# A change to a kernel

A Trainium2 kernel in raw Bass. Each change is traced through the code before it is run; then its result is given, and at the end why.

## The inputs

From the reference program:

~~~python
D_MODEL = 1024
BATCH = 1
SEQ = 512
DEPTH = 1
GRID_W = 64
CTX_LEN = 256
ATTN_HEADS = 4
ATTN_QK_DIM = 64
ATTN_V_DIM = 2 * ATTN_QK_DIM
ATTN_WIDTH = ATTN_HEADS * ATTN_V_DIM
QKV_WIDTH = 3 * ATTN_WIDTH
AXIS_DIM = ATTN_QK_DIM // 2
ROPE_THETA = 10000.0
Q_BLOCK = 128
POOL_WIDTH = D_MODEL - ATTN_WIDTH
POOL_WINDOWS = (2, 4, 8, 16)
N_POOL_GROUPS = len(POOL_WINDOWS)
POOL_GROUP = POOL_WIDTH // N_POOL_GROUPS
IN_WIDTH = QKV_WIDTH + POOL_WIDTH
N_EXPERTS = 64
TOP_K = 8
N_GROUPS = 8
TOPK_GROUPS = 4
EXPERT_DIM = 256
SHARED_DIM = 256
ROUTED_SCALE = 2.5
EXPERT_BLOCK = 256
EPS = 1e-6
kernel_name = "hybrid_diffattn_pool_moe_dit_layer"
_drawn_inputs = setup_inputs
def setup_inputs(seed: int = 0) -> dict:
    key = jax.random.key(seed)
    ks = jax.random.split(key, 32)
    f32 = jnp.float32
    L, D, E, F, FS = DEPTH, D_MODEL, N_EXPERTS, EXPERT_DIM, SHARED_DIM
    def nrm(k, shape, scale=1.0):
        return jax.random.normal(k, shape, f32) * scale
    def gain(k, shape, s=0.05):
        return 1.0 + s * jax.random.normal(k, shape, f32)
    return {
        "x": nrm(ks[0], (BATCH, SEQ, D)),
        "c": nrm(ks[1], (BATCH, D)),
        "ctx": nrm(ks[2], (BATCH, CTX_LEN, D)),
        "c_ctx": nrm(ks[3], (D,)),
        "w_ada": nrm(ks[4], (L, D, 6 * D), D ** -0.5),
        "b_ada": nrm(ks[5], (L, 6 * D), 0.01),
        "g_pre_mix": gain(ks[6], (L, D)),
        "g_post_mix": gain(ks[7], (L, D)),
        "g_pre_ffn": gain(ks[8], (L, D)),
        "g_post_ffn": gain(ks[9], (L, D)),
        "w_in": nrm(ks[10], (L, D, IN_WIDTH), D ** -0.5),
        "lambda_q1": nrm(ks[11], (L, ATTN_QK_DIM), 0.1),
        "lambda_k1": nrm(ks[12], (L, ATTN_QK_DIM), 0.1),
        "lambda_q2": nrm(ks[13], (L, ATTN_QK_DIM), 0.1),
        "lambda_k2": nrm(ks[14], (L, ATTN_QK_DIM), 0.1),
        "g_subln": gain(ks[15], (L, ATTN_V_DIM)),
        "w_pool": nrm(ks[16], (L, N_POOL_GROUPS, POOL_GROUP, POOL_GROUP), POOL_GROUP ** -0.5),
        "b_pool": nrm(ks[17], (L, POOL_WIDTH), 0.01),
        "pool_scale": gain(ks[18], (L, POOL_WIDTH), 0.1),
        "w_out": nrm(ks[19], (L, D, D), D ** -0.5),
        "w_router": nrm(ks[20], (L, D, E), D ** -0.5),
        "router_bias": nrm(ks[21], (L, E), 0.01),
        "w_e_gate": nrm(ks[22], (L, E, D, F), D ** -0.5),
        "w_e_up": nrm(ks[23], (L, E, D, F), D ** -0.5),
        "w_e_down": nrm(ks[24], (L, E, F, D), F ** -0.5),
        "w_sh_gate": nrm(ks[25], (L, D, FS), D ** -0.5),
        "w_sh_up": nrm(ks[26], (L, D, FS), D ** -0.5),
        "w_sh_down": nrm(ks[27], (L, FS, D), FS ** -0.5),
    }
def setup_inputs(seed=0):
    import zlib
    import numpy as np
    out = dict(_drawn_inputs(seed))
    spreads = {}
    factors = {}
    for name, (base, spread) in spreads.items():
        noise = np.random.default_rng([zlib.crc32(name.encode()), seed]).standard_normal(out[name].shape)
        drawn = base * np.exp(spread * noise) if base else spread * noise
        out[name] = __import__('jax').numpy.asarray(drawn.astype(out[name].dtype))
    for name, factor in factors.items():
        out[name] = (out[name] * factor).astype(out[name].dtype)
    return out
~~~

## The kernel

This version passes the check below. Parts that the changes do not touch are left out, as marked.

~~~python
from contextlib import ExitStack
import concourse.bass as bass
import numpy as np
from concourse import mybir
F32 = mybir.dt.float32
F32R = mybir.dt.float32r
I32 = mybir.dt.int32
U32 = mybir.dt.uint32
ALU = mybir.AluOpType
ACT = mybir.ActivationFunctionType
AX = mybir.AxisListType.X
P = 128
D = 1024
KD = D // P
T = 512
NT = T // P
CTX = 256
NC_ = CTX // P
KEYS = CTX + T
NKEY = KEYS // P
HEADS = 4
E = 64
TOPK = 8
F = 256
FJ = F // P
GRID_W = 64
EPS = 1e-6
LAM_INIT = 0.2
SCALE = 64 ** -0.5
ROUTED_SCALE = 2.5
WINDOWS = (2, 4, 8, 16)
FAR = 8192.0
NE = E + 1
SUB = 64
MAXB = 128
CW = KD * F
EW = 3 * CW
IOTA = 128
MAGIC = 12582912.0
PAD = 8
TP = T + 2 * PAD
NB = 6
C_ID = 0
C_TRI = C_ID + P
C_ONE = C_TRI + P
C_IOTA = C_ONE + P
C_JLT = C_IOTA + IOTA
C_TOK = C_JLT + 64
C_U = C_TOK + NT
C_HALF = C_U + 1
C_LO = C_HALF + 1
C_FAC = C_LO + P
C_EPS = C_FAC + 64
C_QUART = C_EPS + 1
NCONST = C_QUART + 1
# ... lines 56 to 85 left out
def build(nc, a, hbuf, sums, out):
    with ExitStack() as ctx:
        def sb(name, shape, dt=F32):
            return ctx.enter_context(nc.sbuf_tensor(name, shape, dt))
        def sem(name):
            return ctx.enter_context(nc.semaphore(name))
        xres = sb("xres", [P, NT, D])
        cst = sb("cst", [P, NCONST])
        rows = sb("rows", [P, 4096])
        vec = sb("vec", [P, 192])
        lamtab = sb("lamtab", [P, 256])
        ntab = sb("ntab", [1, 1], I32)
        ltab = sb("ltab", [1, E], I32)
        slot_idx = sb("slot_idx", [P, 136], I32)
# ... lines 100 to 106 left out
        with ExitStack() as first:
            def sb1(name, shape, dt=F32):
                return first.enter_context(nc.sbuf_tensor(name, shape, dt))
# ... lines 110 to 114 left out
        with ExitStack() as second:
            def sb2(name, shape, dt=F32):
                return second.enter_context(nc.sbuf_tensor(name, shape, dt))
# ... lines 118 to 120 left out
        with ExitStack() as third:
            def sb3(name, shape, dt=F32):
                return third.enter_context(nc.sbuf_tensor(name, shape, dt))
            acc = sb3("acc", [P, 2, NT, D])
            fscr = sb3("fscr", [P, D])
        psum = ctx.enter_context(nc.psum_tensor("psum", [P, 4096], F32))
# ... lines 127 to 161 left out
        headT = actT[:, 2048:3072].rearrange("p (b h q) -> p b h q", b=2, h=HEADS)
        arow = rows[:, :].rearrange("p (r n) -> p r n", r=4)
        w_r = actT[:, 3072:3584].rearrange("p (k e) -> p k e", k=KD)
        kept = heads[:, 6144:7168]
# ... lines 166 to 186 left out
        slot_g = cst[:, C_TRI:C_TRI + 2 * 136].bitcast(I32)
        vraw = rows[:, 1024:1024 + MAXB]
        xT = rows[:, 0:1024].rearrange("p (b k q) -> p b k q", b=2, k=KD)
        ysb = rows[:, 1024:2048].rearrange("p (b n) -> p b n", b=2)
# ... lines 191 to 216 left out
        fssq = vec[:, 168:172]
        frst = vec[:, 172:176]
        btab = vec[:, 176:180]
        rsum = vec[:, 180:184]
# ... lines 221 to 244 left out
        s_hst = [sem(f"h_stored{i}") for i in range(2)]
        s_out = sem("out_stored")
        s_silc = sem("silu_c")
        s_sq = sem("tile_rms")
# ... lines 249 to 269 left out
        s_o = sem("attention_products")
        s_oe = sem("attention_evacuated")
        s_ors = sem("head_rms")
        s_on = sem("heads_normalised")
        s_oT = sem("heads_transposed")
        s_cat = sem("concat_ready")
        s_y = sem("out_projection")
        s_yk = sem("out_projection_kept")
        s_yrs = sem("y_rms")
        s_x1 = sem("x1_ready")
        s_hrs = sem("h_rms")
        s_h = sem("h_ready")
        s_htp = sem("h_transposed")
        s_hte0 = sem("hT_evacuated")
        s_lg = sem("router_logits")
        s_lge = sem("router_exponentials")
        s_sel = sem("selection")
        s_e8 = sem("experts_in_order")
        s_wq = sem("scores_of_selected")
        s_wkr = sem("weights_summed")
        s_slo = sem("places_in_block")
        s_pick = sem("place_onehots")
        s_sh_st = [sem(f"shared_rows_stored{i}") for i in range(NT)]
        s_rk = sem("ranks")
        s_bt = sem("block_columns")
        s_btr = sem("block_rows")
        s_tab = sem("block_table")
        s_gi = sem("gather_indices_set")
        s_si = sem("scatter_indices_set")
        s_clr = sem("first_blocks_cleared")
        s_ab = sem("slot_onehots")
        s_tm = sem("slot_table_products")
        s_idx = sem("slot_table_kept")
        s_cgu = sem("gate_up_copied")
        s_cdn = sem("down_copied")
        s_gt = [sem(f"gathered{i}") for i in range(2)]
        s_xte = sem("block_transposed")
        s_raw = sem("slot_tokens_kept")
        s_sel2 = sem("slot_tokens_by_quarter")
        s_gu = sem("gate_up")
        s_sil = sem("block_silu")
        s_hm = sem("hidden")
        s_ht = sem("hidden_transposed")
        s_hte = sem("hidden_evacuated")
        s_dn = sem("down")
        s_yev = sem("down_evacuated")
        s_scat = [sem(f"scattered{i}") for i in range(2)]
        s_routed = sem("all_scattered")
        s_zero = sem("zeros_ready")
        s_sum0 = sem("sums_cleared")
        s_yin = [[sem(f"sums{j}_loaded{i}") for j in range(2)] for i in range(NT)]
        s_comb = sem("sums_added")
        s_gain = sem("sums_times_gain")
        s_frs = sem("final_rms")
        s_fin = sem("final_ready")
        s_pgo = sem("pool_passed")
        s_ca = sem("act_order")
        s_cd = sem("dve_order")
        block = ctx.enter_context(nc.Block())
        NSMALL = 8
        UNITS = NT * HEADS
        OUT_POOL = [(j, n) for j in range(HEADS, KD) for n in range(2)]
        def kp(w, n):
            return w.rearrange("(p k) n -> p k n", k=n)
        @block.sync
        def _(sp):
            wada = kp(a["w_ada"][0], KD)
            sp.dma_start(ctx_in, a["ctx"].rearrange("b (c p) d -> p (b c) d", p=P)).then_inc(s_ctx, 16)
            sp.dma_start(xres[:], a["x"].rearrange("b (c p) d -> p (b c) d", p=P)).then_inc(s_x, 16)
            for i in range(4):
                sp.dma_start(wa[i], wada[:, 2 * i:2 * i + 2, 0:2 * D]).then_inc(s_wa[i], 16)
            win = kp(a["w_in"][0], KD)
            for i, c0 in enumerate((512, 0, 1536, 1024)):
                sp.dma_start(w_in[:, :, c0:c0 + 512], win[:, :, c0:c0 + 512]).then_inc(s_win[i], 16)
            sp.wait_ge(s_tp, NC_ + NT)
            sp.dma_start(wpool, a["w_pool"][0].rearrange("g c e -> c g e")).then_inc(s_wpool, 16)
            sp.wait_ge(s_pz, 1)
            sp.dma_start(part[0:1, :], a["b_ada"][0:1, 2 * D:6 * D]).then_inc(s_brow, 16)
            for k in range(KD):
                for i in range(2):
                    if k == 0:
                        sp.wait_ge(s_ad2, 1)
                    else:
                        sp.wait_ge(s_part[i], k)
                    sp.dma_start(wrow[i], wada[:, k, 2 * D + 2048 * i:2 * D + 2048 * i + 2048])\
                      .then_inc(s_wrow[i], 16)
            for i in range(2):
                sp.wait_ge(s_part[i], KD)
            for i, name in enumerate(("g_post_mix", "g_pre_ffn", "g_post_ffn")):
                sp.dma_start(grow[:, i, :], a[name].to_broadcast([P, D])).then_inc(s_grow, 16)
            sp.wait_ge(s_ip, 22)
            sp.dma_start(w_out, a["w_out"][0].rearrange("(j p) n -> p j n", p=P)).then_inc(s_wout, 16)
            sp.dma_start(w_r, kp(a["w_router"][0], KD)).then_inc(s_wr, 16)
            sp.dma_start(brow[:], a["router_bias"].to_broadcast([P, E])).then_inc(s_rb, 16)
            def load(n):
                if n == 0:
                    srcs = (a["w_sh_gate"][0].rearrange("(p k) f -> p (k f)", k=KD),
                            a["w_sh_up"][0].rearrange("(p k) f -> p (k f)", k=KD),
                            a["w_sh_down"][0].rearrange("(j p) n -> p j n", j=FJ))
                else:
                    srcs = (a["w_e_gate"][0, n - 1].rearrange("(p k) f -> p (k f)", k=KD),
                            a["w_e_up"][0, n - 1].rearrange("(p k) f -> p (k f)", k=KD),
                            a["w_e_down"][0, n - 1].rearrange("(j p) n -> p j n", j=FJ))
                for s, src in enumerate(srcs):
                    o = (n % NB) * EW + s * CW
                    dst = wring[:, o:o + CW]
                    if s == 2:
                        dst = dst.rearrange("p (j n) -> p j n", j=FJ)
                    sp.dma_start(dst, src).then_inc(s_wl[n % NB], 16)
            def arrived(n):
                sp.wait_ge(s_wl[n % NB], 48 * (n // NB + 1))
                sp.sem_inc(s_w, 1)
            sp.wait_ge(s_zero, 1)
            sp.dma_start(sums[1].rearrange("(p r) (h n) -> p (r h) n", p=P, h=2),
                         zeros.rearrange("p (a n) -> p a n", a=1).to_broadcast([P, 2 * NT, 512]))\
              .then_inc(s_sum0, 16)
            sp.wait_ge(s_adr, 8)
            sp.wait_ge(s_adre, 8)
            load(0)
            sp.wait_ge(s_sum0, 16)
            arrived(0)
            for t in range(NT):
                sp.wait_ge(s_h, t + 1)
                sp.dma_start(hbuf[t * P:(t + 1) * P, :], y1[:, t % 2, :]).then_inc(s_hst[t % 2], 16)
            sp.wait_ge(s_hrs, NT)
            load(1)
            load(2)
            for i in range(2):
                sp.wait_ge(s_hst[i], 16 * NT // 2)
            sp.wait_ge(s_htp, NT)
            load(3)
            sp.wait_ge(s_lg, NT)
            load(4)
            for n in range(1, 3):
                arrived(n)
            sp.wait_ge(s_tm, NT)
            load(5)
            for n in range(3, NB - 2):
                arrived(n)
            for n in range(NB, NE):
                arrived(n - 2)
                if n == NB:
                    sp.wait_ge(s_dn, NT)
                else:
                    if n == NB + 1:
                        sp.wait_ge(s_tab, 1)
                    sp.wait_ge(s_dn, sp.value_load(ltab[0:1, n - NB - 1:n - NB], min_val=NT + 2, max_val=MAXB + NT + 1))
                load(n)
            for n in range(NE - 2, NE):
                arrived(n)
            nb = sp.value_load(ntab[0:1, 0:1], min_val=E, max_val=MAXB - 1)
            pairs = (nb + 1) // 2
            n_scat = [sp.snap(pairs * 16 + 16), sp.snap(pairs * 16 + 32)]
            for i in range(2):
                sp.wait_ge(s_scat[i], n_scat[i])
                for t in range(NT):
                    sp.dma_start(acc[:, i, t, :], sums[i][t * P:(t + 1) * P, :]).then_inc(s_yin[t][i], 16)
            for t in range(NT):
                sp.wait_ge(s_fin, t + 1)
                sp.dma_start(out[0, t * P:(t + 1) * P, :], acc[:, 1, t, :]).then_inc(s_out, 16)
            sp.wait_ge(s_out, 16 * NT)
            sp.wait_ge(s_routed, 1)
        @block.gpsimd
        def _(pool):
            pool.dma_start(rope[:], a["rope"]).then_inc(s_small, 16)
            with nc.allow_non_contiguous_dma(reason="three short vectors as columns"):
                pool.dma_start(gsub, a["g_subln"][0].rearrange("(p k) -> p k", k=1)).then_inc(s_small, 16)
                pool.dma_start(bpool, a["b_pool"][0].rearrange("(g p) -> p g", p=P)).then_inc(s_small, 16)
                pool.dma_start(pscale, a["pool_scale"][0].rearrange("(g p) -> p g", p=P)).then_inc(s_small, 16)
            for i, name in enumerate(("lambda_q1", "lambda_k1", "lambda_q2", "lambda_k2")):
                pool.dma_start(lamv[:, i, :], a[name].to_broadcast([P, 64])).then_inc(s_small, 16)
            pool.wait_ge(s_mod, 2 * KD)
            pool.memset(part, 0.0).then_inc(s_pz, 1)
            pool.wait_ge(s_brow, 16)
            for k in range(KD):
                pool.wait_ge(s_pmul, k + 1)
                if k:
                    pool.wait_ge(s_part[1], k)
                pool.tensor_tensor(part[:, 2048:], part[:, 2048:], wrow[1], ALU.add).then_inc(s_part[1], 1)
            pool.wait_ge(s_ip, 22)
            pool.memset(zeros, 0.0).then_inc(s_zero, 1)
            hrows = hbuf.rearrange("t (h n) -> (t h) n", h=4)
            srows = [x.rearrange("t (h n) -> (t h) n", h=2) for x in sums]
            def gather(b, q, set_by):
                pool.wait_ge(s_gi, set_by)
                pool.sem_inc(s_pgo, 1)
                for s in range(2):
                    pool.indirect_dma_start(xg[:, q, 256 * s:256 * s + 256], None, hrows,
                                            bass.IndirectOffsetOnAxis(gidx[:, q, s:s + 1].bitcast(U32), 0),
                                            bounds_check=4 * T - 1, oob_is_err=False).then_inc(s_gt[q], 16)
            def scatter(b, q, first=False):
                pool.wait_ge(s_si, 1 if first else b + 3)
                pool.sem_inc(s_pgo, 1)
                pool.indirect_dma_start(srows[q], bass.IndirectOffsetOnAxis(sidx[:, q:q + 1].bitcast(U32), 0),
                                        ysb[:, q, :], None, bounds_check=2 * T - 1, oob_is_err=False,
                                        compute_op=ALU.add).then_inc(s_scat[q], 16)
            pool.wait_ge(s_poolout, 4)
            pool.memset(xg[:], 0.0).then_inc(s_clr, 1)
            def score_of_selected(t):
                pool.wait_ge(s_e8, t + 1)
                pool.tensor_tensor(weq[:, t], weq[:, t], sct[:, t:t + 1, :].to_broadcast([P, TOPK, E]), ALU.mult)\
                    .then_inc(s_wq, 1)
            for t in range(NT):
                score_of_selected(t)
            pool.wait_ge(s_htp, NT)
            for i in range(2):
                pool.wait_ge(s_hst[i], 16 * NT // 2)
            pool.wait_ge(s_tm, NT)
            pool.wait_ge(s_clr, 1)
            for q in range(2):
                gather(q, q, 1)
            pool.wait_ge(s_sum0, 16)
            for q in range(2):
                scatter(-1, q, True)
            gather(2, 0, 2)
            for t in range(NT):
                pool.wait_ge(s_sh_st[t], 16)
            nb = pool.value_load(ntab[0:1, 0:1], min_val=E, max_val=MAXB - 1)
            with pool.Fori(0, nb, 2) as i:
                for q in range(2):
                    gather(i + (q + 3), 1 - q, i + (q + 3))
                    scatter(i + (q - 1), 1 - q)
            pairs = (nb + 1) // 2
            scatter(pairs * 2 - 1, 1)
            n_g0 = pool.snap(pairs * 32 + 64)
            n_g1 = pool.snap(pairs * 32 + 32)
            pool.wait_ge(s_gt[0], n_g0)
            pool.wait_ge(s_gt[1], n_g1)
            pool.sem_inc(s_routed, 1)
            for t in range(NT - 1):
                pool.wait_ge(s_comb, t + 1)
                pool.tensor_tensor(acc[:, 1, t, :], acc[:, 0, t, :], arow[:, 3], ALU.mult).then_inc(s_gain, 1)
        @block.scalar
        def _(act):
            order = [0]
            def then(ins):
                order[0] += 1
                ins.then_inc(s_ca, 1)
                act.wait_ge(s_ca, order[0])
            act.dma_start(c2[:, 0, :], a["c"][0].rearrange("(p k) -> p k", k=KD)).then_inc(s_c, 16)
            act.dma_start(c2[:, 1, :], a["c_ctx"].rearrange("(p k) -> p k", k=KD)).then_inc(s_c, 16)
            act.dma_start(cst[:], a["consts"]).then_inc(s_cst, 16)
            act.dma_start(gcol, a["g_pre_mix"][0].rearrange("(p k) -> p k", k=KD)).then_inc(s_gb, 16)
            act.dma_start(bcol, a["b_ada"][0, 0:2 * D].rearrange("(r p k) -> p r k", r=2, k=KD)).then_inc(s_gb, 16)
            act.wait_ge(s_c, 32)
            act.activation(sc2.rearrange("p k s -> p s k"), c2, ACT.Silu).then_inc(s_silc, 1)
            for t in range(NC_ + NT):
                if t == 0:
                    act.wait_ge(s_ctx, 16)
                if t == NC_:
                    act.wait_ge(s_x, 16)
                src = ctx_in[:, t, :] if t < NC_ else xres[:, t - NC_, :]
                then(act.activation(actT[:, 0:D], src, ACT.Square, accum_out=ssq[:, t:t + 1]))
            act.wait_ge(s_cst, 16)
            act.activation(rstd, ssq, ACT.Sqrt, scale=1.0 / D, bias=cst[:, C_EPS:C_EPS + 1]).then_inc(s_sq, 1)
            def keep_turned(t):
                act.wait_ge(s_tp, t + 1)
                dst = hcT[:, :, t * P:(t + 1) * P] if t < NC_ else hxT[:, :, (t - NC_) * P:(t - NC_ + 1) * P]
                act.copy(dst, pp[t % 2][:, :].rearrange("p (k t) -> p k t", k=KD)).then_inc(s_tev, 1)
            for t in range(NC_ + NT - 2):
                keep_turned(t)
            act.wait_ge(s_ad2, 1)
            for n in (2, 3):
                last = act.copy(ada2[:, 512 * n:512 * n + 512], pp[2][32 * n:32 * n + 2, 0:512])
            last.then_inc(s_ad2e, 1)
            for t in range(NC_ + NT - 2, NC_ + NT):
                keep_turned(t)
            act.wait_ge(s_mod, 1)
            then(act.activation(dots, dots, ACT.Exp))
            act.sem_inc(s_sq, 1)
            for n in range(22):
                bank = pp[(n % 4) // 2][:, 512 * (n % 2):512 * (n % 2) + 512]
                act.wait_ge(s_ip, n + 1)
                if n < 4:
                    act.copy(kT[:, n, 0:CTX], bank[:, 0:CTX]).then_inc(s_ipe, 1)
                elif n < 12:
                    if n >= 6:
                        act.wait_ge(s_rope, n - 5)
                    act.copy(raw[:, n % 2, :], bank).then_inc(s_ipe, 1)
                elif n < 16:
                    act.copy(pT[:, n - 12, :], bank).then_inc(s_ipe, 1)
                else:
                    act.copy(vv[:, n - 16, :], bank).then_inc(s_ipe, 1)
                if n % 2 == 0 and 4 <= n < 20:
# ... lines 554 to 556 left out
            def exponentials(u, s):
                if s == 0:
                    if u >= 3:
                        act.wait_ge(s_aTp, u - 2)
                    act.wait_ge(s_nmx, u + 1)
                c0 = 2 * KEYS * (u % 2) + KEYS * s
                act.activation(e12[u % 3][:, s, :], psum[:, c0:c0 + KEYS], ACT.Exp, bias=nmx[:, u % 2, s:s + 1],
                               scale=SCALE, accum_out=lsum[:, u, s:s + 1]).then_inc(s_exp, 1)
            def keep_probabilities(u):
                act.wait_ge(s_aTp, u + 1)
                if u >= 2:
                    act.wait_ge(s_o, u - 1)
                act.copy(aT[:, u % 2].rearrange("p (b c) q -> p b (c q)", b=2),
                         pp[3].rearrange("p (b n) -> p b n", b=2)[:, :, 0:KEYS // 2]).then_inc(s_aTe, 1)
            def keep_head_rows(u):
                t, h = divmod(u, HEADS)
                act.wait_ge(s_o, u + 1)
                act.activation(oall[:, t, h, :], pp[3][:, KEYS // 2:512], ACT.Copy, scale=rl[:, u, 0:1])\
                   .then_inc(s_oe, 1)
            def head_squares(u):
                t, h = divmod(u, HEADS)
                act.wait_ge(s_oe, u + 1)
                act.activation(junk[:, (u % 2) * P:(u % 2) * P + P], oall[:, t, h, :], ACT.Square,
                               accum_out=ossq[:, u:u + 1]).then_inc(s_osq, 1)
                if u:
                    act.wait_ge(s_osq, u)
# ... lines 583 to 594 left out
            def keep_heads_turned(t):
                act.wait_ge(s_oT, t + 1)
                if t >= 2:
                    act.wait_ge(s_y, t - 1)
                act.activation(headT[:, t % 2], pp[2][:, 512 * (t % 2):512 * (t % 2) + 512]
                               .rearrange("p (h q) -> p h q", h=HEADS), ACT.Copy, scale=gsub8).then_inc(s_cat, 1)
            def y_rms(t):
                act.wait_ge(s_y, t + 1)
                then(act.activation(junk, pp[t % 2], ACT.Square, accum_out=yssq[:, t:t + 1]))
                act.activation(yrst[:, t:t + 1], yssq[:, t:t + 1], ACT.Sqrt, scale=1.0 / D,
                               bias=cst[:, C_EPS:C_EPS + 1]).then_inc(s_yrs, 1)
            def h_rms(t):
                act.wait_ge(s_x1, t + 1)
                then(act.activation(junk, xres[:, t, :], ACT.Square, accum_out=hssq[:, t:t + 1]))
                act.activation(hrst[:, t:t + 1], hssq[:, t:t + 1], ACT.Sqrt, scale=1.0 / D,
                               bias=cst[:, C_EPS:C_EPS + 1]).then_inc(s_hrs, 1)
            def keep_h_turned(t):
                act.wait_ge(s_htp, t + 1)
                act.copy(hTt[t], pp[3].rearrange("p (k t) -> p k t", k=KD)).then_inc(s_hte0, 1)
            def logit_exponentials(t):
                act.wait_ge(s_lg, t + 1)
                act.activation(rt[:, 0, t * E:(t + 1) * E], pp[3][:, 0:E], ACT.Exp, scale=-1.0).then_inc(s_lge, 1)
            def table_of(func):
                then(act.activation(vec[:, 188:189], cst[:, C_EPS:C_EPS + 1], func))
            def shared_silu(n):
                act.wait_ge(s_gu, n + 1)
                if n:
                    act.wait_ge(s_hm, n)
                act.activation(sg_sh, pp[2][:, 512 * (n % 2):512 * (n % 2) + F], ACT.Silu).then_inc(s_sil, 1)
            def shared_keep(n):
                act.wait_ge(s_ht, n + 1)
                if n >= 2:
                    act.wait_ge(s_dn, n - 1)
                act.copy(hT_sh[:, n % 2], pp[1][:, 512:512 + F].rearrange("p (j q) -> p j q", j=FJ)).then_inc(s_hte, 1)
            def shared_rows(n):
                act.wait_ge(s_dn, n + 1)
                if n == NT - 1:
                    act.wait_ge(s_sh_st[0], 16)
                act.copy(ysh[n], pp[3 if n == 2 else 0]).then_inc(s_yev, 1)
                act.wait_ge(s_yev, n + 1)
                act.dma_start(sums[0][n * P:(n + 1) * P, :], ysh[n]).then_inc(s_sh_st[n], 16)
            def pick_rows(c):
                if c == 0:
# ... lines 638 to 648 left out
            def down_weights(b):
                e = act.value_load(tab[0:1, bass.ds(b + 1, 1)], min_val=0, max_val=E - 1)
                return e, act.snap(((e + 1) % NB) * EW + 2 * CW)
            def copy_down(e, w0):
                act.wait_ge(s_w, e + 2)
                w = wring[:, bass.ds(w0, CW)].rearrange("p (j n) -> p j n", j=FJ)
                act.wait_ge(s_sh_st[NT - 1], 16)
                act.copy(cur_d[:], w[:, :, D // 2:]).then_inc(s_cdn, 1)
            def gather_index(b, q):
                act.wait_ge(s_xte, b - 1)
                act.copy(gidx[:, q, :], slot_g[:, bass.ds((b + 1) * 2, 2)]).then_inc(s_gi, 1)
            def scatter_index(b, q):
                act.copy(sidx[:, q:q + 1], slot_idx[:, bass.ds(b + 1, 1)]).then_inc(s_si, 1)
# ... lines 662 to 677 left out
            logit_exponentials(1)
            table_of(ACT.Sqrt)
            keep_h_turned(2)
            y_rms(3)
            h_rms(3)
            table_of(ACT.Exp)
            logit_exponentials(2)
            table_of(ACT.Silu)
            act.wait_ge(s_h, NT)
            shared_silu(0)
            keep_h_turned(3)
            table_of(ACT.Exp)
            logit_exponentials(3)
            table_of(ACT.Silu)
            shared_silu(1)
            shared_keep(0)
            shared_silu(2)
            shared_keep(1)
            shared_rows(0)
            pick_rows(0)
            shared_rows(1)
            pick_rows(1)
            shared_keep(2)
            pick_rows(2)
            pick_rows(3)
            shared_silu(3)
            shared_keep(3)
            shared_rows(2)
            shared_rows(3)
            act.wait_ge(s_idx, 2)
            gather_index(2, 0)
            act.wait_ge(s_tab, 1)
            act.sem_inc(s_cdn, 1)
            nb = act.value_load(ntab[0:1, 0:1], min_val=E, max_val=MAXB - 1)
            def keep_y(n, q, scattered):
                act.wait_ge(s_dn, n)
                act.wait_ge(s_scat[q], scattered)
                act.copy(ysb[:, q, :], pp[0][:, 512 * q:512 * q + 512]).then_inc(s_yev, 1)
            with act.Fori(0, nb, 2) as i:
                for q in range(2):
                    e, w0 = down_weights(i + q)
                    act.wait_ge(s_gu, i + (q + NT + 1))
                    act.activation(sg, pp[2][:, 512 * q:512 * q + P], ACT.Silu).then_inc(s_sil, 1)
                    gather_index(i + (q + 3), 1 - q)
                    act.wait_ge(s_dn, i + (q + NT + 1))
                    copy_down(e, w0)
                    keep_y(i + (q + NT + 1), 1 - q, i * 8 + 16)
                    scatter_index(i + (q - 1), 1 - q)
            pairs = (nb + 1) // 2
            keep_y(pairs * 2 + (NT + 1), 1, pairs * 16 + 16)
            scatter_index(pairs * 2 - 1, 1)
            table_of(ACT.Sqrt)
            for t in range(NT):
                act.wait_ge(s_comb, t + 1)
                then(act.activation(fscr[:], acc[:, 0, t, :], ACT.Square, accum_out=fssq[:, t:t + 1]))
                act.activation(frst[:, t:t + 1], fssq[:, t:t + 1], ACT.Sqrt, scale=1.0 / D,
                               bias=cst[:, C_EPS:C_EPS + 1]).then_inc(s_frs, 1)
        @block.tensor
        def _(pe):
            pe.wait_ge(s_cst, 16)
            pe.wait_ge(s_silc, 1)
            def ada_rows(kk):
                if kk % 2 == 0:
                    pe.wait_ge(s_wa[kk // 2], 16)
                for n in range(4):
                    last = pe.matmul(pp[2][32 * n:32 * n + 2, 0:512], sc2[:, kk, :],
                                     wa[kk // 2][:, kk % 2, 512 * n:512 * n + 512], start=(kk == 0),
                                     stop=(kk == KD - 1))
                return last
            def turn(t):
                pe.wait_ge(s_xn, t + 1)
                if t >= 2:
                    pe.wait_ge(s_tev, t - 1)
                for k in range(KD):
                    turned = pe.transpose(pp[t % 2][:, k * P:(k + 1) * P], xn[:, t % 4, k, :], ident)
                turned.then_inc(s_tp, 1)
            for kk in range(KD):
                last = ada_rows(kk)
                if kk in (3, 5):
                    turn(kk - 3)
                    turn(kk - 2)
            last.then_inc(s_ad2, 1)
            for t in range(NC_ + NT - 2, NC_ + NT):
                turn(t)
            for r in range(2):
                pe.wait_ge(s_ad2d if r == 0 else s_ad2e, 1)
                row = ada2[:, r * D:(r + 1) * D].rearrange("s (q k) -> s k q", k=KD)
                for k in range(KD):
                    last = pe.transpose(pp[3][:, (r * KD + k) * 2:(r * KD + k) * 2 + 2], row[:, k, :], ident[0:2, 0:2])
            last.then_inc(s_adc, 1)
            pe.wait_ge(s_tev, NC_ + NT)
            for n in range(22):
                bank = pp[(n % 4) // 2][:, 512 * (n % 2):512 * (n % 2) + 512]
                if n in (0, 4, 12, 16):
                    pe.wait_ge(s_win[(0, 4, 12, 16).index(n)], 16)
                if n >= 4:
                    pe.wait_ge(s_ipe, n - 3)
                for k in range(KD):
                    if n == 0:
                        pe.wait_ge(s_mod, k + 1)
                    elif n == 4:
                        pe.wait_ge(s_mod, KD + k + 1)
                    if n < 4:
                        o, l, r = bank[:, 0:CTX], w_in[:, k, 512 + n * P:512 + (n + 1) * P], hcT[:, k, :]
                    elif n < 16:
# ... lines 783 to 830 left out
            def attend(u):
                pe.wait_ge(s_aTe, u + 1)
                for c in range(NKEY):
                    last = pe.matmul(pp[3][:, KEYS // 2:512], aT[:, u % 2, c, :],
                                     vv[:, c, u % HEADS * P:(u % HEADS + 1) * P], start=(c == 0), stop=(c == NKEY - 1))
                last.then_inc(s_o, 1)
            def out_pool(t, terms):
                if t >= 2:
                    pe.wait_ge(s_yk, t - 1)
                for j, n in terms:
                    pe.matmul(pp[t % 2][:, 512 * n:512 * n + 512], poolT[:, j - HEADS, t * P:(t + 1) * P],
                              w_out[:, j, 512 * n:512 * n + 512], start=(j == HEADS), stop=False)
# ... lines 843 to 852 left out
            def out_heads(t, js):
                pe.wait_ge(s_cat, t + 1)
                for j in js:
                    for n in range(2):
                        last = pe.matmul(pp[t % 2][:, 512 * n:512 * n + 512], headT[:, t % 2, j, :],
                                         w_out[:, j, 512 * n:512 * n + 512], start=False, stop=(j == HEADS - 1))
                if js[-1] == HEADS - 1:
                    last.then_inc(s_y, 1)
# ... lines 861 to 870 left out
            def logits(t):
                if t == 0:
                    pe.wait_ge(s_wr, 16)
                pe.wait_ge(s_hte0, t + 1)
                for k in range(KD):
                    last = pe.matmul(pp[3][:, 0:E], hTt[t][:, k, :], w_r[:, k, :], start=(k == 0), stop=(k == KD - 1))
                last.then_inc(s_lg, 1)
# ... lines 878 to 916 left out
                def later(c):
                    return selt[:, c:c + 1, :].to_broadcast([P, NT - c, E])
# ... lines 919 to 924 left out
            def table_rows():
                pe.wait_ge(s_bt, 1)
                pe.matmul(pp[3][0:1, 512:512 + P], btab[:, 0:1], ident, start=True, stop=True).then_inc(s_btr, 1)
            def slot_table(c):
                pe.wait_ge(s_ab, c + 1)
                pe.wait_ge(s_pick, c + 1)
                for k in range(TOPK):
                    last = pe.matmul(pp[3][:, 0:2 * MAXB], pick[c % 2][:, k, :],
                                     place2[c % 2][:, k].rearrange("p v b -> p (v b)"),
                                     start=(c == 0 and k == 0), stop=(c == NT - 1 and k == TOPK - 1))
                last.then_inc(s_tm, 1)
            def quarters():
                pe.wait_ge(s_raw, 1)
                for s in range(2):
                    for c in range(4):
                        last = pe.matmul(pp[2][32 * c:32 * c + 32, MAXB * s:MAXB * s + MAXB],
                                         cst[:, C_ID + 32 * s:C_ID + 32 * s + 32], vraw, start=True, stop=True)
                last.then_inc(s_sel2, 1)
# ... lines 943 to 954 left out
            def shared_hidden(n):
                pe.wait_ge(s_hm, n + 1)
                if n:
                    pe.wait_ge(s_hte, n)
                for j in range(FJ):
                    last = pe.transpose(pp[1][:, 512 + j * P:512 + (j + 1) * P], hmid_sh[:, j * P:(j + 1) * P], ident)
                last.then_inc(s_ht, 1)
# ... lines 962 to 974 left out
            def weights_of(b):
                e = pe.value_load(tab[0:1, bass.ds(b + 1, 1)], min_val=0, max_val=E - 1)
                return e, pe.snap(((e + 1) % NB) * EW)
            def gate_up(q, w0):
                w = wring[:, bass.ds(w0, 2 * CW)].rearrange("p (u k f) -> p u k f", u=2, k=KD)
# ... lines 980 to 986 left out
            def down(q, w0):
                for j in range(FJ):
                    for g in range(2):
                        last = pe.matmul(pp[0][SUB * g:SUB * g + SUB, 512 * q:512 * q + 512],
                                         hTb[:, q, SUB * j:SUB * j + SUB],
                                         cur_d[:, j, :] if g else wring[:, bass.ds(w0 + (2 * CW + j * D), 512)],
                                         start=(j == 0), stop=(j == FJ - 1))
                last.then_inc(s_dn, 1)
            def turn_hidden(q):
                pe.transpose(pp[3][:, 512 * q:512 * q + P], hmid, ident).then_inc(s_ht, 1)
# ... lines 997 to 1022 left out
            pe.wait_ge(s_tab, 1)
            nb = pe.value_load(ntab[0:1, 0:1], min_val=E, max_val=MAXB - 1)
            pe.wait_ge(s_yev, NT - 1)
            with pe.Fori(0, nb, 2) as i:
                for q in range(2):
                    before = w0 if q else weights_of(i - 1)[1]
# ... lines 1029 to 1039 left out
                    down(1 - q, before)
            pairs = (nb + 1) // 2
            n_down = pe.snap(pairs * 2 + NT)
            pe.wait_ge(s_hm, n_down)
            turn_hidden(1)
            pe.wait_ge(s_hte, n_down)
            n_kept = pe.snap(pairs * 2 + (NT - 1))
            pe.wait_ge(s_yev, n_kept)
            n_copied = pe.snap(pairs * 2 + 1)
            pe.wait_ge(s_cdn, n_copied)
            down(1, weights_of(pairs * 2 - 1)[1])
        @block.vector
        def _(dve):
            order = [0]
            def then(ins):
                order[0] += 1
                ins.then_inc(s_cd, 1)
                dve.wait_ge(s_cd, order[0])
            dve.wait_ge(s_sq, 1)
            then(dve.reciprocal(rstd, rstd))
            for t in range(NC_ + NT):
                src = ctx_in[:, t, :] if t < NC_ else xres[:, t - NC_, :]
                if t >= 4:
                    dve.wait_ge(s_tp, t - 3)
# ... lines 1064 to 1090 left out
            def add_half_row(k):
                if k == 0:
                    dve.wait_ge(s_brow, 16)
                else:
                    dve.wait_ge(s_part[0], k)
                dve.wait_ge(s_wrow[0], 16 * (k + 1))
                dve.scalar_tensor_tensor(part[:, 0:2048], wrow[0], sc2[:, k, 0:1], part[:, 0:2048],
                                         ALU.mult, ALU.add).then_inc(s_part[0], 1)
            for n in range(4, 12):
# ... lines 1100 to 1106 left out
                then(dve.tensor_tensor(dst, dst, swp, ALU.add))
                dve.sem_inc(s_rope, 1)
                if n % 2:
                    add_half_row((n - 5) // 2)
            for g, w in enumerate(WINDOWS):
# ... lines 1112 to 1127 left out
                then(dve.scalar_tensor_tensor(p, cur, 1.0 / w, p, ALU.mult, ALU.subtract))
                dve.sem_inc(s_pd, 1)
                add_half_row(4 + g)
            for g in range(4):
# ... lines 1132 to 1152 left out
            def route(t):
# ... lines 1154 to 1176 left out
                def spread(v):
                    return v.rearrange("p (g a) -> p g a", a=1).to_broadcast([P, 8, 8])
# ... lines 1179 to 1184 left out
                then(dve.tensor_scalar(selt[:, t, :], msk[:, t, :], 2e38, None, ALU.is_ge))
                dve.sem_inc(s_sel, 1)
                then(dve.tensor_tensor(msk[:, t, :], selt[:, t, :], cst[:, C_LO:C_LO + E], ALU.mult))
                then(dve.max(e8[:, t * TOPK:(t + 1) * TOPK], msk[:, t, :]))
# ... lines 1189 to 1191 left out
            def score_maxima(u):
                c0 = 2 * KEYS * (u % 2)
                dve.wait_ge(s_sc, u + 1)
                if u >= 2:
                    dve.wait_ge(s_nmx, u - 1)
                then(dve.tensor_reduce(mx[:, u % 2], psum[:, c0:c0 + 2 * KEYS].rearrange("p (s n) -> p s n", s=2), AX, ALU.max))
                dve.tensor_scalar(nmx[:, u % 2], mx[:, u % 2], -SCALE, None, ALU.mult).then_inc(s_nmx, 1)
            def difference(u):
                e = e12[u % 3]
                dve.wait_ge(s_exp, 2 * u + 2)
                then(dve.reciprocal(rl[:, u], lsum[:, u]))
                then(dve.tensor_scalar(ratio[:, u:u + 1], lsum[:, u, 0:1], rl[:, u, 1:2], lam, ALU.mult, ALU.mult))
                dve.scalar_tensor_tensor(e[:, 0, :], e[:, 1, :], ratio[:, u:u + 1], e[:, 0, :],
                                         ALU.mult, ALU.add).then_inc(s_a, 1)
            def normalise_heads(t):
                dve.tensor_tensor(oall[:, t], oall[:, t],
                                  orst[:, t * HEADS:(t + 1) * HEADS].rearrange("p (h a) -> p h a", a=1)
                                  .to_broadcast([P, HEADS, P]), ALU.mult).then_inc(s_on, 1)
            def mix_into_x(t):
                y = y1[:, t % 2, :]
                dve.wait_ge(s_yrs, t + 1)
                if t >= 2:
                    dve.wait_ge(s_hst[t % 2], 16 * (t // 2))
                    dve.wait_ge(s_htp, t - 1)
                then(dve.reciprocal(yrst[:, t:t + 1], yrst[:, t:t + 1]))
                then(dve.scalar_tensor_tensor(y, pp[t % 2], yrst[:, t:t + 1], arow[:, 0], ALU.mult, ALU.mult))
                dve.sem_inc(s_yk, 1)
                dve.tensor_tensor(xres[:, t, :], xres[:, t, :], y, ALU.add).then_inc(s_x1, 1)
            def expert_input(t):
                dve.wait_ge(s_hrs, t + 1)
                then(dve.reciprocal(hrst[:, t:t + 1], hrst[:, t:t + 1]))
                h = y1[:, t % 2, :]
                then(dve.scalar_tensor_tensor(h, xres[:, t, :], hrst[:, t:t + 1], arow[:, 2], ALU.mult, ALU.mult))
                dve.tensor_tensor(h, h, arow[:, 1], ALU.add).then_inc(s_h, 1)
            score_maxima(0)
            for k in range(UNITS + 1):
# ... lines 1228 to 1239 left out
            def shared_mid(n):
                dve.wait_ge(s_sil, n + 1)
                if n:
                    dve.wait_ge(s_ht, n)
                dve.tensor_tensor(hmid_sh, sg_sh, pp[2][:, 512 * (n % 2) + F:512 * (n % 2) + 2 * F], ALU.mult)\
                   .then_inc(s_hm, 1)
# ... lines 1246 to 1259 left out
            def weights_of_selected(t0, t1):
                dve.wait_ge(s_wq, t1)
                dve.tensor_reduce(wk[:, t0 * TOPK:t1 * TOPK], weq[:, t0:t1].rearrange("p c k e -> p (c k) e"), AX,
                                  ALU.add).then_inc(s_wkr, 1)
# ... lines 1264 to 1292 left out
            def block_table():
                then(dve.tensor_scalar(ltab[0:1, :], cum[0:1, :], float(NT + 1), None, ALU.add))
                then(dve.tensor_copy(ntab[0:1, 0:1], cum[0:1, E - 1:E]))
                dve.wait_ge(s_btr, 1)
                dve.tensor_scalar(tab[0:1, 0:1], ones[0:1, 0:1], 0.0, None, ALU.mult)
                then(dve.tensor_scalar(tab[0:1, P + 1:P + 16], ones[0:1, 0:15], float(E - 1), None, ALU.mult))
                then(dve.tensor_copy(tab[0:1, 1:P + 1], pp[3][0:1, 512:512 + P]))
                dve.sem_inc(s_tab, 1)
            def onehots(c):
                if c >= 2:
                    dve.wait_ge(s_tm, c - 1)
                def col(v, n):
                    return v[:, c * TOPK:(c + 1) * TOPK].rearrange("p (k a) -> p k a", a=1).to_broadcast([P, TOPK, n])
                def row(c0, n):
                    return cst[:, c0:c0 + n].rearrange("p (a n) -> p a n", a=1).to_broadcast([P, TOPK, n])
                b = place2[c % 2]
                then(dve.tensor_tensor(b[:, :, 1, :], row(C_IOTA, MAXB), col(sblk, MAXB), ALU.is_equal))
                then(dve.tensor_scalar(b[:, :, 0, :], b[:, :, 1, :], cst[:, C_TOK + c:C_TOK + c + 1], None, ALU.mult))
                dve.tensor_tensor(b[:, :, 1, :], b[:, :, 1, :], col(wk, MAXB), ALU.mult).then_inc(s_ab, 1)
            onehots(0)
            shared_mid(2)
            onehots(1)
            block_table()
            onehots(2)
            onehots(3)
            dve.wait_ge(s_tm, NT)
            dve.tensor_copy(vraw, pp[3][:, 0:MAXB]).then_inc(s_raw, 1)
            dve.tensor_scalar(slot_idx[:, 1:1 + MAXB], pp[3][:, 0:MAXB], cst[:, C_HALF:C_HALF + 1], None, ALU.add)
            then(dve.tensor_copy(slot_w[:, 0:MAXB], pp[3][:, MAXB:2 * MAXB]))
            dve.sem_inc(s_idx, 1)
            dve.wait_ge(s_sel2, 1)
            tok = pp[2][:, 0:2 * MAXB].rearrange("p (s b) -> p b s", s=2)
            dve.tensor_scalar(gidx[:], tok[:, 0:2, :], 2.0, cst[:, C_QUART:C_QUART + 1], ALU.mult, ALU.add)\
               .then_inc(s_gi, 1)
            dve.tensor_scalar(slot_g[:, 2 + 2 * MAXB:2 * 136], ident[:, 0:14], 0.0, 4 * FAR, ALU.mult, ALU.add)
            then(dve.tensor_scalar(slot_g[:, 2:2 + 2 * MAXB].rearrange("p (b s) -> p b s", s=2), tok, 2.0,
                                   cst[:, C_QUART:C_QUART + 1], ALU.mult, ALU.add))
            dve.sem_inc(s_idx, 1)
            def gate_up_weights(b):
                e = dve.value_load(tab[0:1, bass.ds(b + 1, 1)], min_val=0, max_val=E - 1)
                return e, dve.snap(((e + 1) % NB) * EW)
            def copy_gate_up(e, w0, q):
                dve.wait_ge(s_w, e + 2)
                w = wring[:, bass.ds(w0, 2 * CW)].rearrange("p (u k f) -> p u k f", u=2, k=KD)
                dve.wait_ge(s_sh_st[1 + q], 16)
                dve.tensor_copy(cur_g[:, q], w[:, :, :, P:]).then_inc(s_cgu, 1)
            def turn_block(q, gathered):
                dve.wait_ge(s_gt[q], gathered)
                dve.transpose(xT[:, q].rearrange("p k (s r) -> p s k r", s=2),
                              xg[:, q, :].rearrange("p (s r k) -> p s k r", s=2, k=KD)).then_inc(s_xte, 1)
            copy_gate_up(*gate_up_weights(0), 0)
            shared_mid(3)
            dve.wait_ge(s_clr, 1)
            turn_block(0, 32)
            nb = dve.value_load(ntab[0:1, 0:1], min_val=E, max_val=MAXB - 1)
            with dve.Fori(0, nb, 2) as i:
                for q in range(2):
                    e, w0 = gate_up_weights(i + (q + 1))
                    dve.wait_ge(s_gu, i + (q + NT))
                    copy_gate_up(e, w0, 1 - q)
                    turn_block(1 - q, i * 16 + 32 * (q + 1))
                    dve.wait_ge(s_sil, i + (q + NT + 1))
                    dve.scalar_tensor_tensor(hmid, sg, slot_w[:, bass.ds(i + q, 1)],
                                             pp[2][:, 512 * q + P:512 * q + 2 * P], ALU.mult, ALU.mult)\
                       .then_inc(s_hm, 1)
                    dve.wait_ge(s_ht, i + (q + NT + 2))
                    dve.tensor_copy(hTb[:, q, :], pp[3][:, 512 * q:512 * q + P]).then_inc(s_hte, 1)
            def add_sums(t):
                for i in range(2):
                    dve.wait_ge(s_yin[t][i], 16)
                dve.tensor_tensor(acc[:, 0, t, :], acc[:, 0, t, :], acc[:, 1, t, :], ALU.add).then_inc(s_comb, 1)
            def finish(t):
                dve.wait_ge(s_frs, t + 1)
                then(dve.reciprocal(frst[:, t:t + 1], frst[:, t:t + 1]))
                if t < NT - 1:
                    dve.wait_ge(s_gain, t + 1)
                dve.scalar_tensor_tensor(acc[:, 1, t, :], acc[:, 1, t, :], frst[:, t:t + 1], xres[:, t, :],
                                         ALU.mult, ALU.add).then_inc(s_fin, 1)
            for t in range(NT - 1):
                add_sums(t)
            finish(0)
            add_sums(NT - 1)
            finish(1)
            dve.wait_ge(s_comb, NT)
            then(dve.tensor_tensor(acc[:, 1, NT - 1, :], acc[:, 0, NT - 1, :], arow[:, 3], ALU.mult))
            finish(2)
            finish(3)
_INS = ["x", "c", "ctx", "c_ctx", "w_ada", "b_ada", "g_pre_mix", "g_post_mix", "g_pre_ffn", "g_post_ffn", "w_in",
        "lambda_q1", "lambda_k1", "lambda_q2", "lambda_k2", "g_subln", "w_pool", "b_pool", "pool_scale", "w_out",
        "w_router", "router_bias", "w_e_gate", "w_e_up", "w_e_down", "w_sh_gate", "w_sh_up", "w_sh_down"]
def kernel(**inputs):
    import concourse.bacc as bacc
    from concourse.bass_utils import run_bass_kernel_spmd as run
    nc = bacc.Bacc("TRN2", target_bir_lowering=False, num_devices=1)
    arrays, aps = {}, {}
    for name in _INS:
        arr = np.ascontiguousarray(inputs[name])
        arrays[f"in_{name}"] = arr
        aps[name] = nc.dram_tensor(f"in_{name}", arr.shape, mybir.dt.from_np(arr.dtype), kind="ExternalInput").ap()
    arrays["in_consts"], arrays["in_rope"] = constants()
    aps["rope"] = nc.dram_tensor("in_rope", (P, 2 * T), F32, kind="ExternalInput").ap()
    aps["consts"] = nc.dram_tensor("in_consts", (P, NCONST), F32, kind="ExternalInput").ap()
    out = nc.dram_tensor("out_y", (1, T, D), F32, kind="ExternalOutput").ap()
    hbuf = nc.dram_tensor("h_rows", (T, D), F32, kind="Internal").ap()
    sums = [nc.dram_tensor(f"expert_sums{i}", (T, D), F32, kind="Internal").ap() for i in range(2)]
    build(nc, aps, hbuf, sums, out)
    r = run(nc, [arrays], core_ids=[0])
    return r.results[0]["out_y"]
~~~

## The check

Each version is built for the chip and then run in the instruction-level simulator with its race detector on. The run must end, and the outputs must be finite and agree with the reference within bounds. A version can fail by a data race, a semaphore race, a deadlock, NaN or inf, wrong values, a read of memory that it has not written, or a refusal by the build. The simulator fills memory that was never written with NaN and refuses most reads of bytes that still belong to an earlier tile.

## Change 1, to the kernel above

~~~diff
--- before.py
+++ after.py
@@ -319,7 +319,7 @@
         s_sum0 = sem("sums_cleared")
         s_yin = [[sem(f"sums{j}_loaded{i}") for j in range(2)] for i in range(NT)]
         s_comb = sem("sums_added")
-        s_gain = sem("sums_times_gain")
+        s_mixed = [sem(f"mixed_rows_stored{i}") for i in range(NT)]
         s_frs = sem("final_rms")
         s_fin = sem("final_ready")
         s_pgo = sem("pool_passed")
@@ -389,6 +389,9 @@
             sp.wait_ge(s_sum0, 16)
             arrived(0)
             for t in range(NT):
+                if t < NT - 1:
+                    sp.wait_ge(s_x1, t + 1)
+                    sp.dma_start(out[0, t * P:(t + 1) * P, :], xres[:, t, :]).then_inc(s_mixed[t], 16)
                 sp.wait_ge(s_h, t + 1)
                 sp.dma_start(hbuf[t * P:(t + 1) * P, :], y1[:, t % 2, :]).then_inc(s_hst[t % 2], 16)
             sp.wait_ge(s_hrs, NT)
@@ -417,18 +420,12 @@
                 load(n)
             for n in range(NE - 2, NE):
                 arrived(n)
-            nb = sp.value_load(ntab[0:1, 0:1], min_val=E, max_val=MAXB - 1)
-            pairs = (nb + 1) // 2
-            n_scat = [sp.snap(pairs * 16 + 16), sp.snap(pairs * 16 + 32)]
-            for i in range(2):
-                sp.wait_ge(s_scat[i], n_scat[i])
-                for t in range(NT):
-                    sp.dma_start(acc[:, i, t, :], sums[i][t * P:(t + 1) * P, :]).then_inc(s_yin[t][i], 16)
+            sp.wait_ge(s_routed, 1)
             for t in range(NT):
-                sp.wait_ge(s_fin, t + 1)
-                sp.dma_start(out[0, t * P:(t + 1) * P, :], acc[:, 1, t, :]).then_inc(s_out, 16)
+                sp.dma_start(acc[:, 0, t, :], sums[0][t * P:(t + 1) * P, :]).then_inc(s_yin[t][0], 16)
+            sp.wait_ge(s_fin, NT)
+            sp.dma_start(out[0, (NT - 1) * P:NT * P, :], acc[:, 0, NT - 1, :]).then_inc(s_out, 16)
             sp.wait_ge(s_out, 16 * NT)
-            sp.wait_ge(s_routed, 1)
         @block.gpsimd
         def _(pool):
             pool.dma_start(rope[:], a["rope"]).then_inc(s_small, 16)
@@ -491,14 +488,19 @@
                     scatter(i + (q - 1), 1 - q)
             pairs = (nb + 1) // 2
             scatter(pairs * 2 - 1, 1)
+            n_even = pool.snap(pairs * 16 + 16)
+            n_odd = pool.snap(pairs * 16 + 32)
+            pool.wait_ge(s_scat[0], n_even)
+            pool.wait_ge(s_scat[1], n_odd)
+            pool.sem_inc(s_routed, 1)
+            for t in range(NT - 1):
+                pool.wait_ge(s_mixed[t], 16)
+                pool.wait_ge(s_fin, t + 1)
+                pool.dma_start(out[0, t * P:(t + 1) * P, :], acc[:, 0, t, :], accum_op=ALU.add).then_inc(s_out, 16)
             n_g0 = pool.snap(pairs * 32 + 64)
             n_g1 = pool.snap(pairs * 32 + 32)
             pool.wait_ge(s_gt[0], n_g0)
             pool.wait_ge(s_gt[1], n_g1)
-            pool.sem_inc(s_routed, 1)
-            for t in range(NT - 1):
-                pool.wait_ge(s_comb, t + 1)
-                pool.tensor_tensor(acc[:, 1, t, :], acc[:, 0, t, :], arow[:, 3], ALU.mult).then_inc(s_gain, 1)
         @block.scalar
         def _(act):
             order = [0]
@@ -727,6 +729,9 @@
             keep_y(pairs * 2 + (NT + 1), 1, pairs * 16 + 16)
             scatter_index(pairs * 2 - 1, 1)
             table_of(ACT.Sqrt)
+            act.wait_ge(s_routed, 1)
+            for t in range(NT):
+                act.dma_start(acc[:, 1, t, :], sums[1][t * P:(t + 1) * P, :]).then_inc(s_yin[t][1], 16)
             for t in range(NT):
                 act.wait_ge(s_comb, t + 1)
                 then(act.activation(fscr[:], acc[:, 0, t, :], ACT.Square, accum_out=fssq[:, t:t + 1]))
@@ -1362,21 +1367,19 @@
                     dve.wait_ge(s_yin[t][i], 16)
                 dve.tensor_tensor(acc[:, 0, t, :], acc[:, 0, t, :], acc[:, 1, t, :], ALU.add).then_inc(s_comb, 1)
             def finish(t):
+                y = acc[:, 0, t, :]
                 dve.wait_ge(s_frs, t + 1)
                 then(dve.reciprocal(frst[:, t:t + 1], frst[:, t:t + 1]))
-                if t < NT - 1:
-                    dve.wait_ge(s_gain, t + 1)
-                dve.scalar_tensor_tensor(acc[:, 1, t, :], acc[:, 1, t, :], frst[:, t:t + 1], xres[:, t, :],
-                                         ALU.mult, ALU.add).then_inc(s_fin, 1)
-            for t in range(NT - 1):
+                last = dve.scalar_tensor_tensor(y, y, frst[:, t:t + 1], arow[:, 3], ALU.mult, ALU.mult)
+                if t == NT - 1:
+                    then(last)
+                    last = dve.tensor_tensor(y, y, xres[:, t, :], ALU.add)
+                last.then_inc(s_fin, 1)
+            add_sums(0)
+            for t in range(1, NT):
                 add_sums(t)
-            finish(0)
-            add_sums(NT - 1)
-            finish(1)
-            dve.wait_ge(s_comb, NT)
-            then(dve.tensor_tensor(acc[:, 1, NT - 1, :], acc[:, 0, NT - 1, :], arow[:, 3], ALU.mult))
-            finish(2)
-            finish(3)
+                finish(t - 1)
+            finish(NT - 1)
 _INS = ["x", "c", "ctx", "c_ctx", "w_ada", "b_ada", "g_pre_mix", "g_post_mix", "g_pre_ffn", "g_post_ffn", "w_in",
         "lambda_q1", "lambda_k1", "lambda_q2", "lambda_k2", "g_subln", "w_pool", "b_pool", "pool_scale", "w_out",
         "w_router", "router_bias", "w_e_gate", "w_e_up", "w_e_down", "w_sh_gate", "w_sh_up", "w_sh_down"]
~~~

### Trace

1. The diff, hunk by hunk.
 - Semaphores: `s_gain` goes; `s_mixed[0..3]` arrive.
 - sp, h loop: for t = 0..2, a wait on `s_x1` and a store of `xres[:, t, :]` to `out`, incrementing `s_mixed[t]`.
 - sp, tail: the `nb` load and both `s_scat` waits go. `s_routed` is waited first, only `acc[:, 0]` is loaded, and one store of tile 3 from `acc[:, 0, 3]` follows `s_fin` ≥ 4. The final `s_routed` wait goes.
 - pool, tail: `s_scat` waits, then `s_routed`, then three accumulating DMAs into `out`; the `s_gt` waits come last; the gain multiplies go.
 - act, tail: a wait on `s_routed`, then four loads of `acc[:, 1]` from `sums[1]`.
 - dve, tail: `finish` works in place in `acc[:, 0, t]`, multiplies by `arow[:, 3]`, and adds `xres` only for t = 3; the order of calls changes.

2. New and removed names. No printed line keeps `s_gain`: its increment was in pool and its wait in `finish`, and both are deleted. `s_mixed[3]` is created and never used. The net is three more semaphores. The printed declarations come to about 75 names, with some 45 declaration lines left out, so the kernel stays below the 256 on the core, of which some are reserved.

3. Does the early sp wait on `s_x1` stall the h loop? For t = 0 sp waits `s_x1` ≥ 1, then `s_h` ≥ 1. `expert_input(t)` waits `s_hrs`, which act posts after its own wait on `s_x1` ≥ t+1. So each `s_h` wait already implied the new one. For t = 2, `mix_into_x(2)` needs `s_hst[0]` ≥ 16, from the store sp issued at t = 0, ahead of the t = 2 wait. No cycle arises.

4. Is `xres[:, t, :]` final when it is stored? `s_x1` is attached to `dve.tensor_tensor(xres[:, t, :], xres[:, t, :], y, ALU.add)`, so its completion precedes the DMA. Later printed uses only read it: `h_rms`, `expert_input`, and `finish(3)` for tile 3. The old `finish` needed the same residual at the end. No later writer is printed, so the DMA has no write racing its read.

5. Scatter counts. `scatter(-1, q, True)` gives 16 on each semaphore. Each loop trip scatters once on q = 1 and once on q = 0, for 16·pairs each. The last `scatter(pairs * 2 - 1, 1)` adds 16 to `s_scat[1]`. Totals: 16·pairs + 16 and 16·pairs + 32. With nb = 64, pairs = 32: 528 and 544. `n_even` and `n_odd` equal these totals, so a met wait means that every scatter has landed.

6. Reads of `sums`. Pool increments `s_routed` after both waits. sp reads `sums[0]` and act reads `sums[1]` after `s_routed` ≥ 1. The clear of `sums[1]` was covered by pool's `s_sum0` wait, and the shared rows of `sums[0]` by `pool.wait_ge(s_sh_st[t], 16)`. Both precede the scatters of the loop, hence both reads.

7. `acc` lies in the `third` stack, whose space may be that of the closed stacks, the weight ring among them. Can a load land over bytes still being used?
 - The removed code loaded half 0 after `s_scat[0]` alone; now both halves wait for both totals. The last scatter follows act's `keep_y`, which follows PE's last `down`; that waits `s_hm` for the last block, posted by dve after its last `copy_gate_up`. `copy_down` is on act itself and is waited through `s_cdn`.
 - For act's new queue: is sp's last ring load ordered before it? sp's `arrived` waits `s_wl` and then increments `s_w`; act's `copy_down` waits `s_w` ≥ e + 2, which is 65 for e = 63. All 65 loads have then landed. Closed.

8. Gathers not waited for on `s_gt` at that time. `turn_block` last waits 32·pairs on `s_gt[1]` and 32·pairs + 32 on `s_gt[0]`, while the totals are 32·pairs + 32 and 32·pairs + 64. One gather per buffer is therefore waited for by no `turn_block`. Is that new? In the removed code the `acc` loads followed `s_scat` and never `s_gt` either, over the same 32 KiB of `acc`. The place of `xg` is in lines left out, but the set of bytes and their ordering are not weakened. Pool still waits both totals before it ends.

9. dve tail by hand. The order is add 0, add 1, finish 0, add 2, finish 1, add 3, finish 2, finish 3. `add_sums(0)` waits both `s_yin[0][0]` and `s_yin[0][1]`, each a single DMA's 16. Act waits `s_comb` ≥ 1, squares `acc[:, 0, 0, :]`, waits through `then`, and posts `s_frs` on the Sqrt. `finish(0)` waits that before overwriting the tile, so act's read is over. The reciprocal is closed by `then` before `frst` is used as a scalar. The middle trip, t = 1, works with `s_comb` ≥ 2 and `s_frs` ≥ 2. For t = 3 `then(last)` separates the product from the addition of `xres`. `s_fin` rises once per tile, to 4. No wait points back at a later instruction.

10. Operands. `arow[:, 3]` is `rows[:, 3072:4096]`; `xT`, `vraw` and `ysb` stay below column 2048, so the gain row survives, and the dve queue read it at the same place before. `scalar_tensor_tensor` in place has equal patterns in and out, all in SBUF from partition 0. Arithmetic: y·rstd·gain, plus x1, is the old formula in another order.

11. The accumulating DMA. For t = 0, pool waits `s_mixed[0]` ≥ 16, so the x1 rows are in `out`, and `s_fin` ≥ 1, attached to the last write of `acc[:, 0, 0, :]`. The Trainium skill's DMA page allows accumulation only from GpSimd, which is the issuer, and warns that another access to the same bytes must be waited for; the `s_mixed` wait does that. Tiles are disjoint rows, and tile 3 is a plain store by sp only. Both sides are fp32, so there is no cast. The keyword `accum_op` on `dma_start` occurs nowhere else in the printed kernel; whether the builder takes it is not decided by a printed line.

12. `s_out` now has increments from two queues: three from pool, one from sp. Could a wait be met by a mixture? The only wait is `sp.wait_ge(s_out, 16 * NT)` = 64, the sum of all four, so only the complete set meets it. The skill's warning on shared DMA semaphores concerns intermediate values, and none is waited.

13. Deadlock over `s_routed`: pool reaches it after the last scatter, which needs `scatter_index`, issued by act before its wait. sp reaches its wait after the last `arrived`, and no one else needs sp in between. Nothing circular.

14. Weighing: no fault was found. The riskiest new access is pool's read-modify-write of `out` after sp's plain store from another queue; `pool.wait_ge(s_mixed[t], 16)` closes it. The remaining doubt is the builder's handling of that DMA form. The forecast is a pass.

Verdict before the run: it passes the check (chance of passing: 86 in 100).

### Result

The version failed with a semaphore race.

~~~text
SemaphoreRace: SP (I-1045) increments semaphore 138:out_stored from 48 to 64 and is not ordered after Pool (I-4167)'s wait for it >= 48, which can be met by Pool (I-1211) (incremented it to 16), Pool (I-1214) (incremented it to 32), Pool (I-1217) (incremented it to 48) and also by Pool (I-1214) (incremented it to 32), Pool (I-1217) (incremented it to 48) and this update: on hardware the wait may pass after either.
~~~

## Trying a fix

The message says that Pool waits for `s_out` ≥ 48, and that SP's increment of 16 is ordered neither after that wait nor after the three Pool increments that it counts. No printed Pool line waits on `s_out`; its number, I-4167 against I-1217 for the third DMA, makes a wait added at Pool's end likely. The 48 is Pool's own total: `accum_op=ALU.add).then_inc(s_out, 16)` for t = 0..2. SP's store of tile 3 supplies the fourth 16, so two Pool completions plus SP's also give 48. Change 1 set this off by giving Pool's DMAs SP's semaphore. Step 12 counted only `sp.wait_ge(s_out, 16 * NT)`. Pool's DMAs need a semaphore of their own, awaited by SP as well; that keeps both stores concurrent. No other printed semaphore mixes Pool's DMAs with another queue's.

~~~diff
--- before.py
+++ after.py
@@ -320,5 +320,6 @@
         s_yin = [[sem(f"sums{j}_loaded{i}") for j in range(2)] for i in range(NT)]
         s_comb = sem("sums_added")
-        s_mixed = [sem(f"mixed_rows_stored{i}") for i in range(NT)]
+        s_mixed = [sem(f"mixed_rows_stored{i}") for i in range(NT - 1)]
+        s_added = sem("rows_added")
         s_frs = sem("final_rms")
         s_fin = sem("final_ready")
@@ -426,5 +427,6 @@
             sp.wait_ge(s_fin, NT)
             sp.dma_start(out[0, (NT - 1) * P:NT * P, :], acc[:, 0, NT - 1, :]).then_inc(s_out, 16)
-            sp.wait_ge(s_out, 16 * NT)
+            sp.wait_ge(s_out, 16)
+            sp.wait_ge(s_added, 16 * (NT - 1))
         @block.gpsimd
         def _(pool):
@@ -497,5 +499,5 @@
                 pool.wait_ge(s_mixed[t], 16)
                 pool.wait_ge(s_fin, t + 1)
-                pool.dma_start(out[0, t * P:(t + 1) * P, :], acc[:, 0, t, :], accum_op=ALU.add).then_inc(s_out, 16)
+                pool.dma_start(out[0, t * P:(t + 1) * P, :], acc[:, 0, t, :], accum_op=ALU.add).then_inc(s_added, 16)
             n_g0 = pool.snap(pairs * 32 + 64)
             n_g1 = pool.snap(pairs * 32 + 32)
~~~

`s_added` rises only by Pool's three DMAs, to 48, so a wait for 48 counts every increment there is. `s_out` rises once, to 16, from SP alone. SP still waits for all four stores. The unused `s_mixed[3]` goes, so the number of semaphores stays the same. The waits add no cycle, because Pool's DMAs do not depend on SP's end. What remains is a fault hidden behind this one, such as a data race on `out` or `acc`; steps 6 to 11 make that unlikely. Chance of passing: 91 in 100.

The patched version passed the check.

The run confirms that, once Pool's DMAs raise `s_added` alone, the reported race is gone and no second fault shows; the patched version was not run on a chip. The patch cures the fault: 48 then stands only for Pool's three DMAs. It gives up no overlap and no part of the change. The place of Pool's wait stays an inference. Removing the unused `s_mixed[3]` was not tested alone, and no further printed place needs mending.

## Why change 1 failed

The rule that decides: an increment that a `>=` wait did not count does not make that wait ambiguous when it is ordered after the wait, or after the increments that the wait counted. SP's was ordered after neither, since nothing that SP waits for before its store, `s_routed` and `s_fin` included, follows the completion of Pool's accumulating DMAs. Before the change SP alone incremented `s_out`. The Trainium skill's DMA page says that a wait on a semaphore shared by DMAs in flight can pass before the earlier one has landed, so an early pass on a chip is possible (not run).

The trace in hindsight. Step 12 went wrong. It asked the right question, then closed it with "The only wait is `sp.wait_ge(s_out, 16 * NT)` = 64" and "none is waited". That counted source lines only and assumed that the built program holds no other wait on the semaphore. The diff showed the unordered increments, though not that wait. The step cited the skill's warning about a shared DMA semaphore and set it aside because only the full total was awaited in the source. Step 14's "no fault was found" falls with it. The counts in steps 5 and 8 recount correctly. Step 2's net of three does too, but its 75 is the number of printed semaphores; the printed names are 62, since some of them hold lists. Step 11's doubt about `accum_op` is answered by the results: the failing and the patched version were both built with it.

To carry over. When a change makes a second engine increment a semaphore that one engine had to itself, give Pool's DMAs a semaphore of their own, as here; for other increments, check for each wait that every increment it does not count is ordered after that wait or after the increments it counts; a wait for the full total elsewhere does not make one engine's partial count unambiguous, and a wait for that partial count may not stand in the source.
